# A change to a kernel

A Trainium2 kernel in Tile. Each change is traced through the code before it is run; then its result is given, and at the end why.

## The inputs

From the reference program:

~~~python
D_MODEL = 1024
BATCH = 1
SEQ = 128
DEPTH = 1
DEC_BATCH = 1
DEC_SEQ = 1024
PAST_LEN = 128
GRID_W = 64
HEAD_DIM = 64
N_HEADS = 4
ATTN_W = N_HEADS * 2 * HEAD_DIM
LRU_W = D_MODEL // 4
LRU_BLOCKS = 4
LRU_BW = LRU_W // LRU_BLOCKS
CONV_W = 4
FOURIER_W = D_MODEL // 4
FOURIER_GROUPS = 4
FOURIER_GW = FOURIER_W // FOURIER_GROUPS
MIX_W = ATTN_W + LRU_W + FOURIER_W
IN_W = 3 * ATTN_W + 2 * LRU_W + FOURIER_W
FFN_HIDDEN = -(-8 * D_MODEL // (3 * 256)) * 256
ROPE_BASE = 10000.0
RG_C = 8.0
Q_BLOCK = 128
EPS = 1e-6
kernel_name = "hybrid_diff_lru_fourier_prefix_dit_step"
_drawn_inputs = setup_inputs
def setup_inputs(seed: int = 0) -> dict:
    key = jax.random.key(seed)
    ks = jax.random.split(key, 26)
    f32 = jnp.float32
    D = D_MODEL
    def nrm(k, shape, s=1.0):
        return jax.random.normal(k, shape, f32) * s
    a_c = jax.random.uniform(ks[23], (DEPTH, 2, LRU_W), f32, minval=0.9, maxval=0.999)
    s = a_c ** (1.0 / RG_C)
    lru_lambda = jnp.log(s) - jnp.log1p(-s)
    return {
        'x_prompt': nrm(ks[0], (BATCH, SEQ, D)),
        'x_sample': nrm(ks[1], (DEC_BATCH, DEC_SEQ, D)),
        'cache_k': nrm(ks[2], (DEC_BATCH, DEPTH, PAST_LEN, N_HEADS, 2, HEAD_DIM)),
        'cache_v': nrm(ks[3], (DEC_BATCH, DEPTH, PAST_LEN, N_HEADS, 2 * HEAD_DIM)),
        'state_lru': nrm(ks[4], (DEC_BATCH, DEPTH, 2, LRU_W), 0.5),
        'c': nrm(ks[5], (DEC_BATCH, D)),
        'c_ctx': nrm(ks[6], (D,)),
        'w_mod': nrm(ks[7], (DEPTH, D, 6 * D), 0.5 * D ** -0.5),
        'b_mod': nrm(ks[8], (DEPTH, 6 * D), 0.01),
        'g_pre_mix': 1.0 + nrm(ks[9], (DEPTH, D), 0.05),
        'g_post_mix': 1.0 + nrm(ks[10], (DEPTH, D), 0.05),
        'g_pre_ffn': 1.0 + nrm(ks[11], (DEPTH, D), 0.05),
        'g_post_ffn': 1.0 + nrm(ks[12], (DEPTH, D), 0.05),
        'w_in': nrm(ks[13], (DEPTH, D, IN_W), D ** -0.5),
        'w_out': nrm(ks[14], (DEPTH, MIX_W, D), MIX_W ** -0.5),
        'w_lambda': nrm(ks[15], (DEPTH, 4, HEAD_DIM), 0.1),
        'g_subln': 1.0 + nrm(ks[16], (DEPTH, 2 * HEAD_DIM), 0.05),
        'conv_w': nrm(ks[17], (DEPTH, CONV_W, LRU_W), CONV_W ** -0.5),
        'conv_b': nrm(ks[18], (DEPTH, LRU_W), 0.01),
        'lru_wa': nrm(ks[19], (DEPTH, 2, LRU_BLOCKS, LRU_BW, LRU_BW), LRU_BW ** -0.5),
        'lru_ba': nrm(ks[20], (DEPTH, 2, LRU_W), 0.01),
        'lru_wx': nrm(ks[21], (DEPTH, 2, LRU_BLOCKS, LRU_BW, LRU_BW), LRU_BW ** -0.5),
        'lru_bx': nrm(ks[22], (DEPTH, 2, LRU_W), 0.01),
        'lru_lambda': lru_lambda,
        'w_gate_up': nrm(ks[24], (DEPTH, D, 2 * FFN_HIDDEN), D ** -0.5),
        'w_down': nrm(ks[25], (DEPTH, FFN_HIDDEN, D), FFN_HIDDEN ** -0.5),
    }
def setup_inputs(seed=0):
    import zlib
    import numpy as np
    out = dict(_drawn_inputs(seed))
    spreads = {}
    factors = {'cache_k': 6.989,
     'cache_v': 5.817,
     'state_lru': 4.466,
     'g_post_mix': 3.618,
     'g_pre_ffn': 2.936,
     'g_post_ffn': 4.088,
     'w_lambda': 2.893,
     'g_subln': 6.435,
     'lru_ba': 46.308,
     'lru_bx': 8.0}
    for name, (base, spread) in spreads.items():
        noise = np.random.default_rng([zlib.crc32(name.encode()), seed]).standard_normal(out[name].shape)
        drawn = base * np.exp(spread * noise) if base else spread * noise
        out[name] = __import__('jax').numpy.asarray(drawn.astype(out[name].dtype))
    for name, factor in factors.items():
        out[name] = (out[name] * factor).astype(out[name].dtype)
    return out
~~~

## The kernel

This version passes the check below. Parts that the changes do not touch are left out, as marked.

~~~python
import math
from collections import deque
import numpy as np
import concourse.bass as bass
import concourse.tile as tile
from concourse import mybir
F32 = mybir.dt.float32
F32R = mybir.dt.float32r
AF = mybir.ActivationFunctionType
OP = mybir.AluOpType
AX = mybir.AxisListType
PSUM = bass.MemoryType.PSUM
P = 128
D = 1024
NL = 1024
NP = 128
T = NL + NP
NT = T // P
KT = D // P
CW = 384
NCH = T // CW
HID = 2816
NJ = HID // P
# ... lines 24 to 30 left out
UNITS = [("xf", 0, 0), ("xf", 1, 0), ("k", 0, 0), ("k", 0, 1), ("k", 1, 0), ("k", 1, 1),
         ("q", 0, 0), ("q", 0, 1), ("xr", 0, 0), ("gr", 0, 0), ("xr", 1, 0), ("gr", 1, 0),
         ("q", 1, 0), ("q", 1, 1)]
_BASE = {"xr": 1536, "gr": 1792, "xf": 2048}
# ... lines 35 to 43 left out
def _tables():
# ... lines 45 to 49 left out
    t["dft_l"] = cs.reshape(2, 4, P, 512).transpose(2, 0, 1, 3)
# ... lines 51 to 53 left out
    for b in range(2):
        s = slice(b * 64, b * 64 + 64)
# ... lines 56 to 68 left out
    ang = (rc[:, None, :] * inv[None, :, None]).astype(f32).reshape(32, NL)
# ... lines 70 to 73 left out
def _layout(inp):
    a = {k: np.asarray(v) for k, v in inp.items()}
    o = {}
    o["x"] = np.concatenate([a["x_sample"][0], a["x_prompt"][0]], 0)
    r = np.arange(P)
    cols = []
    for kind, u, p in UNITS:
        if kind in _BASE:
            cols.append(_BASE[kind] + u * P + r)
        else:
            cols.append((512 if kind == "k" else 0) + (4 * u + r // 32) * 64
                        + ((r % 32) // 16) * 32 + p * 16 + r % 16)
    w = a["w_in"][0]
    wu = w[:, np.concatenate(cols)].reshape(KT, P, 14, P).transpose(2, 1, 0, 3)
# ... lines 88 to 95 stand in the diff
    o["w_mod1"] = wm[:, 2048:]
    col = lambda v: v.reshape(-1, P).T
    vec = [col(a["b_mod"][0]), col(a["g_pre_mix"][0]), col(a["g_post_mix"][0]),
           col(a["g_pre_ffn"][0]), col(a["g_post_ffn"][0]), col(a["g_subln"][0]),
           a["conv_w"][0].reshape(4, 2, P).transpose(2, 1, 0).reshape(P, 8),
           col(a["conv_b"][0]), col(a["lru_ba"][0]), col(a["lru_bx"][0]),
           col(a["lru_lambda"][0]), col(a["state_lru"][0, 0]),
           np.stack([a["c"][0].reshape(KT, P), a["c_ctx"].reshape(KT, P)], 2)
           .transpose(1, 0, 2).reshape(P, 16)]
    o["vec"] = np.concatenate(vec, 1)
    bd = np.zeros((P, 2, 2, 2, P), np.float32)
    for gi, n in enumerate(("lru_wa", "lru_wx")):
        for u in range(2):
            for b in range(2):
                s = slice(b * 64, b * 64 + 64)
                bd[s, :, gi, u, s] = a[n][0, :, 2 * u + b].transpose(1, 0, 2)
    o["lru_w"] = bd
    ck = a["cache_k"][0, 0].reshape(P, 8, 2, 2, 16).transpose(3, 2, 4, 1, 0).reshape(64, 8, P)
    o["cache_kt"] = np.concatenate([ck, ck], 0)
    o["cache_v"] = a["cache_v"][0, 0].reshape(P, 512)
    o["w_lambda"] = a["w_lambda"][0].reshape(1, 256)
# ... lines 117 to 119 left out
_OUTS = {"y": (T, D), "new_k": (P, 512), "new_v": (P, 512), "new_h": (2, 256)}
def _body(tc, nc, A):
    PE, ACT, DVE, POOL, SP = nc.tensor, nc.scalar, nc.vector, nc.gpsimd, nc.sync
    def pool(name, bufs=1, side="left", space=None, **kw):
        if space is not None:
            kw["space"] = space
        return tc.alloc_tile_pool(name=name, bufs=bufs, side=side, **kw)
# ... lines 127 to 129 left out
    def copy(eng, out, in_):
        if eng is ACT:
            ACT.activation(out, in_, AF.Copy)
        else:
            eng.tensor_copy(out, in_)
    def lo(out, x, hi, eng=DVE):
        eng.tensor_tensor(out, x, hi.bitcast(F32), op=OP.subtract)
    def rstd(out, ssq, n, eps_ap=None):
        POOL.tensor_scalar(out, ssq, 1.0 / n, EPS if eps_ap is None else eps_ap,
                           op0=OP.mult, op1=OP.add)
        POOL.tensor_tensor(out, out, mhalf[:, :out.shape[1]], op=OP.pow)
    def mm3(out, wh, wl, xh, xl, first, last):
        PE.matmul(out, wh, xl, start=first, stop=False)
        PE.matmul(out, wh, xh, start=False, stop=False)
        PE.matmul(out, wl, xh, start=False, stop=last)
    QH = tc.dram_tile([512, T], F32, name="QH")
    QL = tc.dram_tile([512, T], F32, name="QL")
    KH = tc.dram_tile([512, T], F32, name="KH")
    KL = tc.dram_tile([512, T], F32, name="KL")
    VS = tc.dram_tile([T, 512], F32, name="VS")
# ... lines 150 to 155 stand in the diff
    ident = cp.tile([P, P], F32, name="ident")
    mhalf = cp.tile([P, 16], F32, name="mhalf")
    M = cp.tile([P, 2, 48], F32, name="M")
    S1 = cp.tile([P, 2, KT], F32, name="S1")
    S2 = cp.tile([P, 2, KT], F32, name="S2")
    nlam = cp.tile([P, 1], F32, name="nlam")
    gsub = cp.tile([P, 1], F32, name="gsub")
    cm = cp.tile([P, KT, 32], F32, name="cm")
    V = {k: vec[:, s:e] for k, (s, e) in _V.items()}
    hp = pool("h")
    hh = hp.tile([P, KT, T], F32R, name="hh")
    hl = hp.tile([P, KT, T], F32R, name="hl")
    wp = pool("win")
    st = pool("startup")
    fw = pool("xf", side="right")
    xft = [fw.tile([P, T], F32, name=f"xft{u}") for u in range(2)]
    mm = pool("mm", bufs=2, space=PSUM)
    ax = pool("aux", bufs=1, space=PSUM, side="right")
# ... lines 174 to 176 left out
    def load_x(t):
        n, i = divmod(t, 3)
        if i == 0:
            xch[n] = st.tile([P, 3, D], F32, name=f"x{n}", tag="x", bufs=4)
        xts[t] = xch[n][:, i]
        SP.dma_start(xts[t], A["x"][t * P:(t + 1) * P])
    def load_raw(i):
        raws[i] = wp.tile([P, D], F32, name=f"raw{i}", tag="raw", bufs=2)
        SP.dma_start(raws[i], A["w_in_u"][i])
    def split_w(i):
        w = wp.tile([P, 2, KT, P], F32R, name=f"w{i}", tag="w", bufs=4)
        r = raws.pop(i).rearrange("p (k c) -> p k c", c=P)
        copy(ACT, w[:, 0], r)
        lo(w[:, 1], r, w[:, 0])
        wsl[i] = w
    def mod_mm(bank, w, k):
        n = w.shape[1] // 4
# ... lines 194 to 196 left out
    def mod_rows(bank, pl, name, w):
        rows = pl.tile([P, 512], F32, name=f"rows{name}", tag="rows", bufs=1)
        copy(DVE, rows[:, :w], bank[:, :w])
        return rows
    def mod_cols(rows, name, c0, w, tag):
# ... lines 202 to 206 left out
        cs = slice(c0 // P, c0 // P + 4 * nb)
        bm = V["b_mod"][:, cs].rearrange("p (j b) -> p j b", b=nb)
        for r in range(2):
            DVE.tensor_tensor(M[:, r, cs].rearrange("p (j b) -> p j b", b=nb),
                              bv[:, :, :, r], bm, op=OP.add)
    LD, LM = 3, 1
    SP.dma_start(vec, A["vec"])
    SP.dma_start(ident, A["ident"])
    POOL.memset(mhalf, -0.5)
    POOL.memset(cm, 0.0)
    ACT.activation(cm[:, :, 0:2], V["cond"].rearrange("p (k r) -> p k r", r=2), AF.Silu)
    wm = {}
    def load_wm0(s):
        for q in range(4):
            t = wm[s, q] = st.tile([P, 2, 2, 256], F32, name=f"wm{s}{q}", tag="wm", bufs=6)
            SP.dma_start(t.rearrange("p k g c -> p (k g c)"),
                         A["w_mod0"][s, :, D * q:D * (q + 1)])
# ... lines 224 to 232 left out
    ssx = st.tile([P, NT], F32, name="ssx")
    rsx = st.tile([P, NT], F32, name="rsx")
    junk = hh[:, KT - 1, 0:D]
    def norm_x(t):
        c = slice(t, t + 1)
        ACT.activation(junk, xts[t], AF.Square, accum_out=ssx[:, c])
        rstd(rsx[:, c], ssx[:, c], D)
        DVE.tensor_scalar(xts[t], xts[t], rsx[:, c], None, op0=OP.mult)
    def turn_x(n, k0, k1, eng):
# ... lines 242 to 246 left out
        if k0 == 0:
            xT[n] = st.tile([P, KT, CW], F32, name=f"xT{n}", tag="x", bufs=4)
        copy(eng, xT[n][:, k0:k1], b[:, :k1 - k0, :CW])
    def modulate(n, k):
        u = st.tile([P, CW], F32, name=f"u{n}_{k}", tag="u", bufs=3)
        c0 = n * CW
        for a, b, r in ([(0, CW, 0)] if n < 2 else [(0, 256, 0), (256, CW, 1)]):
            s, h = S1[:, r, k:k + 1], M[:, r, k:k + 1]
            x = xT[n][:, k, a:b]
            ACT.activation(hh[:, k, c0 + a:c0 + b], x, AF.Identity, scale=s, bias=h)
            DVE.tensor_scalar(u[:, a:b], x, s, h, op0=OP.mult, op1=OP.add)
        lo(hl[:, k, c0:c0 + CW], u, hh[:, k, c0:c0 + CW], POOL if (n + 2 * k) % 6 == 1 else DVE)
    rows0 = {}
    def mod0_mm(s):
        bank = aux(f"mod0{s}", "a")
        for k in range(KT):
            w = wm.pop((s, k // 2)) if k % 2 else wm[s, k // 2]
# ... lines 264 to 268 left out
        copy(DVE, rows0[s], bank[:, :P])
    def mod0_cols(s):
        bt = aux(f"modt0{s}", "b")
        PE.transpose(bt[:, :P], rows0.pop(s), ident)
        ks = slice(2 * s, 2 * s + 2)
        v = lambda x: x.rearrange("p (g k) -> p g k", g=2)[:, :, ks]
        bv = bt[:, :P].rearrange("p (g j q) -> p g j q", g=2, j=2)
        for r in range(2):
            DVE.tensor_tensor(v(M[:, r, 0:16]), bv[:, :, :, r], v(V["b_mod"][:, 0:16]), op=OP.add)
            DVE.scalar_tensor_tensor(S1[:, r, ks], M[:, r, 8 + 2 * s:10 + 2 * s], 1.0,
                                     V["g_pre_mix"][:, ks], op0=OP.add, op1=OP.mult)
# ... lines 280 to 300 left out
    for i, (n, k) in enumerate(steps):
        if i + LD < len(steps):
            modulate(*steps[i + LD])
        for u in range(2):
            mm3(psu[u][:, n, :CW], wsl[u][:, 0, k], wsl[u][:, 1, k],
                hh[:, k, n * CW:(n + 1) * CW], hl[:, k, n * CW:(n + 1) * CW],
# ... lines 307 to 319 left out
    src = A["w_lambda"]
    SP.dma_start(wl.rearrange("p a b -> p (a b)"),
                 bass.AP(tensor=src.tensor, offset=src.offset, ap=[[0, P], [1, 256]]))
    pr = st.tile([P, 2, 64], F32, name="pr")
    for i in range(2):
        DVE.tensor_tensor(pr[:, i], wl[:, 2 * i], wl[:, 2 * i + 1], op=OP.mult)
    dt = st.tile([P, 2], F32, name="dt")
    DVE.tensor_reduce(dt, pr, axis=AX.X, op=OP.add)
    ACT.activation(dt, dt, AF.Exp)
    DVE.tensor_tensor(nlam, dt[:, 1:2], dt[:, 0:1], op=OP.subtract)
    DVE.tensor_scalar(nlam, nlam, LI, None, op0=OP.subtract)
    DVE.tensor_scalar(gsub, V["g_subln"], 1.0 - LI, None, op0=OP.mult)
    def mod_gen(mb):
        w = {}
        def load(i):
            s, k = divmod(i, KT)
            w[i] = mb.tile([P, D], F32, name=f"wmb{i}", tag="wmb", bufs=3)
            SP.dma_start(w[i], A["w_mod1"][k * P:(k + 1) * P, s * D:(s + 1) * D])
        for i in range(2):
            load(i)
        for _ in range(4):
            yield
        for s in range(4):
            bank = aux(f"modb{s}", "b")
            for k in range(KT):
# ... lines 345 to 347 left out
                mod_mm(bank, w.pop(i), k)
# ... lines 349 to 351 left out
            mod_cols(rows, f"b{s}", 2048 + s * D, 256, "b")
            yield
        for r in range(2):
            DVE.scalar_tensor_tensor(S2[:, r], M[:, r, 32:40], 1.0, V["g_pre_ffn"],
                                     op0=OP.add, op1=OP.mult)
        DVE.tensor_scalar(S2, S2, math.sqrt(D), None, op0=OP.mult)
        gt = mb.tile([P, 2, 2, KT], F32, name="gt")
        for g, (kk, n) in enumerate(((16, "g_post_mix"), (40, "g_post_ffn"))):
# ... lines 360 to 370 left out
    def store_mix(stage, k, src, parts=3):
# ... lines 372 to 397 left out
        for _ in range(5):
# ... lines 399 to 460 left out
    def lru_consts(f):
# ... lines 462 to 464 left out
        tmp = f.tile([P, 4], F32, name="sptmp")
        ACT.activation(tmp, V["lam"], AF.Exp, scale=-1.0)
        ACT.activation(tmp, tmp, AF.Ln, bias=1.0)
# ... lines 468 to 473 left out
        while not all(n in lru for n in names):
            yield 0.3
    def lru_gates(f, lw):
        for u in range(2):
# ... lines 478 to 492 left out
            for d in range(2):
# ... lines 494 to 498 left out
                for gi, (dst, bn) in enumerate(((i_, "bx"), (r, "ba"))):
                    for n in range(3):
# ... lines 501 to 503 left out
                        ACT.activation(dst[:, n * LCH:(n + 1) * LCH], b[:, :LCH], AF.Sigmoid,
                                       bias=V[bn][:, cc])
# ... lines 506 to 591 left out
    class Queue:
        def __init__(self, wait):
            self.wait, self.ready, self.items = wait, 0.0, deque()
        def step(self):
            while self.items:
                try:
                    return next(self.items[0]) or self.wait
# ... lines 599 to 615 left out
        while any(q.items for q in ql):
            tick(1.0)
    P_ = {}
    def evac(i, ps):
        kind, u, p = UNITS[i]
        src = ps[:, :, :CW]
# ... lines 622 to 676 left out
            r = wp.tile([P, 4, 256], F32, name=f"vr{half}{q}", tag="raw", bufs=2)
# ... lines 678 to 682 left out
    for i in range(2, NU):
        ps = mm.tile([P, 3, 512], F32, name=f"pu{i}", tag="mm")
# ... lines 685 to 700 left out
        v = kv.tile([P, 10, P], F32, name=f"av{h}", tag="av", bufs=2)
        hs = slice(h * P, (h + 1) * P)
        for half, src in ((0, KH), (1, KL)):
# ... lines 704 to 714 left out
    def load_q(h, c):
        q = kv.tile([P, 2, 2, CW], F32R, name=f"qs{h}{c}", tag="qs", bufs=2)
        hs = slice(h * P, (h + 1) * P)
        for half, (s0, s1) in ((0, (QH, QL)), (1, (QL, QH))):
            ps_ = slice(64 * half, 64 * half + 64)
            for st_, src in ((0, s0), (1, s1)):
                s = src[hs].rearrange("(m d) t -> d m t", m=2)
                rdma(SP, q[ps_, st_], s[:, :, c * CW:(c + 1) * CW])
        qsl[h, c] = q
    ckh = {}
    def cache_hi(h):
        ckh[h] = kv.tile([P, 2, P], F32R, name=f"ckh{h}", tag="ckh", bufs=1)
        copy(ACT, ckh[h], heads[h][2])
    def cache_lo(h):
        ks, v, ck = heads[h]
        copy(DVE, ks[0:64, :, NL:NL + P], ckh[h][0:64].bitcast(F32))
        lo(ks[64:128, :, NL:NL + P], ck[64:128], ckh[h][64:128])
    mm.release()
    vp = pool("vps", bufs=6, space=PSUM, reuse_waits="tile")
    load_v(1)
    def v_tile(half, t, b):
        cs = slice(256 * half, 256 * half + 256)
        ts_ = slice(t * P, (t + 1) * P)
        b = b[:, :256]
        for k in range(KT):
            mm3(b, hh[:, k, ts_], hl[:, k, ts_], vw[half][0][:, k], vw[half][1][:, k],
                k == 0, k == KT - 1)
            yield k
        if half:
            vs = vst[:, t % 8]
        else:
            vs = (kq["nk"][:, 256 * (t % 2):256 * (t % 2) + 256] if t % 4 > 1 else
                  wp.tile([P, D], F32, name=f"vs{t}", tag="raw", bufs=2)[:, :256])
        copy(ACT, vs, b)
        SP.dma_start(VS[ts_, cs], vs)
        if t == NT - 1:
            SP.dma_start(A["new_v"][:, cs], vs)
    for t in range(NT):
# ... lines 753 to 757 left out
    P_["lru"].release()
    P_["res"].release()
    P_["kq"].release()
    vp.release()
    kv = pool("kv", side="right", reuse_waits="tile")
    aw = pool("aw", side="right")
    sc = pool("sc", bufs=2, space=PSUM, reuse_waits="tile")
    vst = wp.tile([P, 8, 256], F32, name="vst", tag="w", bufs=4)
    def v_second():
        for t in range(NT):
            yield from v_tile(1, t, aux(f"v1{t}", "ab"[t % 2]))
    vgen = v_second()
    def v_steps(n):
        for _ in range(n):
            next(vgen, None)
    def load_wo(k):
        wor[k] = al.tile([P, D], F32, name=f"wor{k}", tag="wor", bufs=2)
        SP.dma_start(wor[k], A["w_out"][k * P:(k + 1) * P])
    def split_wo(k, n):
        c = slice(512 * n, 512 * n + 512)
        copy(ACT, woh[:, k, c], wor[k][:, c])
    def split_wo_lo(k, n):
        c = slice(512 * n, 512 * n + 512)
        lo(wol[:, k, c], wor[k][:, c], woh[:, k, c])
    LEAD, VS1, VS2, VS3, V1, V2 = 3, 3, 2, 3, 8, 44
    units = [(h, t) for h in range(NH) for t in range(NT)]
    N = len(units)
    U = {}
    def scores(n, m, part=(0, 3)):
        h, t = units[n]
        ks = heads[h][0]
        c, i = divmod(t, 3)
        q = qsl[h, c]
        lat = t < 8
        w, nb, k0 = (CW, 3, 0) if lat else (P, 1, NL + P)
# ... lines 793 to 804 left out
        DVE.tensor_reduce(nm, s, axis=AX.XY, op=OP.max, negate=True)
        U[n]["s", m] = (s, nm, nb * w)
    def expo(n, m):
# ... lines 808 to 810 left out
        ACT.activation(p[:, :w].rearrange("p (n c) -> p n c", n=s.shape[1]), s, AF.Exp,
                       bias=nm, accum_out=ss)
        U[n]["p", m] = (p, ss)
    def coef(n):
# ... lines 815 to 817 left out
        DVE.scalar_tensor_tensor(c, c, nlam, d["p", 0][1], op0=OP.mult, op1=OP.mult)
        d["c"] = c
    def weights(n, eng):
# ... lines 821 to 824 left out
        if eng is DVE:
            DVE.scalar_tensor_tensor(w[:, :nk], p1, d["c"], p0, op0=OP.mult, op1=OP.add)
        else:
            POOL.tensor_scalar(w[:, :nk], p1, d["c"], 1.0, op0=OP.mult, op1=OP.mult)
            POOL.tensor_tensor(w[:, :nk], w[:, :nk], p0, op=OP.add)
        d["w"] = w
    def tgroup(n, g, eng, extra=None):
# ... lines 832 to 837 left out
        if extra is not None:
            PE.transpose(b[:, CW:], U[extra]["on"], ident)
        th = aw.tile([P, CW], F32, name=f"th{n}{g}", tag="wth", bufs=6)
        copy(eng, th[:, :kn * P], b[:, :kn * P])
# ... lines 842 to 854 left out
    def ocopy(n):
        o = aw.tile([P, P], F32, name=f"ob{n}", tag="ob", bufs=3)
        copy(ACT, o, U[n]["o"])
        U[n]["o"] = o
    def osquare(n):
        d = U[n]
        o = d["o"]
        jk = aw.tile([P, P], F32, name=f"jk{n}", tag="jk", bufs=1)
        so = aw.tile([P, 1], F32, name=f"so{n}", tag="so", bufs=4)
        ACT.activation(jk, o, AF.Square, accum_out=so)
        d["so"] = so
    def oscale1(n):
# ... lines 867 to 869 left out
        POOL.tensor_scalar(e0, s0, EPS, s0, op0=OP.mult, op1=OP.mult)
        rstd(d["so"], d["so"], P, e0)
    def oscale2(n):
        d = U[n]
        on = aw.tile([P, P], F32, name=f"on{n}", tag="on", bufs=3)
        DVE.tensor_scalar(on, d["o"], d["so"], None, op0=OP.mult)
        d["on"] = on
    stg = {}
    def finish_hi(n, ps):
        h, t = units[n]
        c, i = divmod(t, 3)
        if i == 0:
            stg[h, c] = (al.tile([P, CW], F32R, name=f"mxh{n}", tag="mxh", bufs=2),
                         al.tile([P, CW], F32R, name=f"mxl{n}", tag="mxl", bufs=2))
        s = slice(i * P, (i + 1) * P)
        ACT.activation(stg[h, c][0][:, s], ps, AF.Copy, scale=gsub)
    def finish_lo(n, ps):
        h, t = units[n]
        c, i = divmod(t, 3)
        mh, ml = stg[h, c]
        s = slice(i * P, (i + 1) * P)
        DVE.scalar_tensor_tensor(ml[:, s], ps, gsub, mh[:, s].bitcast(F32),
                                 op0=OP.mult, op1=OP.subtract)
        if i == 2:
            for dst, t_ in ((MH, mh), (ML, ml)):
                rdma(SP, dst[h * P:(h + 1) * P, c * CW:(c + 1) * CW], t_)
        del U[n]
    mt, xt = {}, {}
    def load_mix(t, ks=((0, KT),)):
        if t not in mt:
            mt[t] = [mx.tile([P, KT, P], F32R, name=f"mt{n}{t}", tag=f"mt{n}", bufs=2)
                     for n in "hl"]
        for k0, k1 in ks:
            for dst, src in zip(mt[t], (MH, ML)):
                rdma(SP, dst[:, k0:k1], src[k0 * P:k1 * P, t * P:(t + 1) * P]
                     .rearrange("(k p) t -> p k t", p=P))
    def load_x1in(t):
        xt[t] = mx.tile([P, D], F32, name=f"x1{t}", tag="x1", bufs=2)
        SP.dma_start(xt[t], A["x"][t * P:(t + 1) * P])
    KORD = [4, 5, 6, 7, 0, 1, 2, 3]
    def grow(dst, gi, r):
        s = GR[gi, 8 * r:8 * r + 8, :]
        SP.dma_start(dst, bass.AP(tensor=s.tensor, offset=s.offset, ap=[[0, P], [1, D]]))
    def oproj_mm(t, o):
        a, b = mt.pop(t)
        for n in range(2):
            c = slice(512 * n, 512 * n + 512)
            for ki, k in enumerate(KORD):
# ... lines 918 to 945 stand in the diff
    def op_gen():
        for t in range(NT):
            if t == 0:
                load_mix(1)
                load_x1in(1)
            opsum[t] = [op[t % 2].tile([P, 512], F32, name=f"op{t}{n}", tag=f"op{n}")
                        for n in range(2)]
            for ki, _ in enumerate(oproj_mm(t, opsum[t])):
                yield t, ki
    opg = op_gen()
    def has(n):
        return 0 <= n < N
# ... lines 958 to 966 left out
    for n in range(N + 7):
        a, t_, v, c = n, n - 3, n - 4, n - 6
        if n == LEAD:
            v_steps(NT * KT + 1)
            wp.release()
            hp.release()
            ax.release()
            wo = pool("wo")
            woh = wo.tile([P, KT, D], F32R, name="woh")
            wol = wo.tile([P, KT, D], F32R, name="wol")
            mx = pool("mx")
            al = pool("al")
            tp = pool("tp", bufs=1, space=PSUM, side="right")
            G1 = mx.tile([P, D], F32, name="G1")
            ovec = mx.tile([P, NT, 4], F32, name="ovec")
            grow(G1, 0, 0)
        if n == N - 2:
            load_mix(0, ((4, KT), (0, 3)))
        if n == N:
            load_mix(0, ((3, 4),))
            load_x1in(0)
            sc.release()
            dn = pool("dnps", bufs=2, space=PSUM)
            op = [pool(f"op{i}", space=PSUM) for i in range(2)]
# ... lines 991 to 1013 left out
        if N < n < N + 7:
            next(opg)
# ... lines 1016 to 1021 left out
        if has(n - 1):
            coef(n - 1)
            if not on_dve:
                weights(n - 1, POOL)
# ... lines 1026 to 1033 left out
        elif has(c) and not has(t_):
            bt = tp.tile([P, 512], F32, name=f"tl{n}", tag="tp")
            PE.transpose(bt[:, CW:], U[c]["on"], ident)
        if has(c):
            finish_hi(c, bt[:, CW:])
# ... lines 1039 to 1042 left out
        if N < n < N + 7:
            next(opg)
        if has(a):
            expo(a, 1)
        if has(c):
            finish_lo(c, bt[:, CW:])
        if has(v - 1):
            oscale2(v - 1)
        if has(n - 1) and on_dve:
            weights(n - 1, DVE)
        if 4 <= n < 28 and n % 3 != 2:
            split_wo((n - 4) // 3, 0 if n % 3 == 1 else 1)
        if 5 <= n < 29 and n % 3 != 0:
            split_wo_lo((n - 5) // 3, 0 if n % 3 == 2 else 1)
        if has(a) and units[a][1] == 6 and units[a][0] + 1 < NH:
            cache_hi(units[a][0] + 1)
        if has(a) and units[a][1] == 7 and units[a][0] + 1 < NH:
            cache_lo(units[a][0] + 1)
    tp.release()
# ... lines 1062 to 1241 stand in the diff
    fv = fin.tile([P, NT, 2], F32, name="fv")
    xr = {}
# ... lines 1244 to 1250 stand in the diff
        for n in range(2):
            DVE.scalar_tensor_tensor(x[:, n], fg.pop((t, n)), fv[:, t, 0:1], x[:, n],
                                     op0=OP.mult, op1=OP.add)
            if t == NT - 1:
# ... lines 1255 to 1280 stand in the diff
    import concourse.bacc as _bacc
    from concourse.bass_utils import run_bass_kernel_spmd as _run
    arrays = _layout(inputs)
    nc = _bacc.Bacc("TRN2", target_bir_lowering=False, num_devices=1)
    A = {}
    for n, a in arrays.items():
        A[n] = nc.dram_tensor("in_" + n, a.shape, mybir.dt.from_np(a.dtype), kind="ExternalInput").ap()
    for n, s in _OUTS.items():
        A[n] = nc.dram_tensor("out_" + n, s, F32, kind="ExternalOutput").ap()
    with tile.TileContext(nc) as tc:
        with tc.manual_schedule():
            _body(tc, nc, A)
    r = _run(nc, [{"in_" + n: a for n, a in arrays.items()}], core_ids=[0]).results[0]
    y = r["out_y"]
    return (y[NL:].reshape(1, NP, D), y[:NL].reshape(1, NL, D),
            r["out_new_k"].reshape(1, 1, NP, NH, 2, 64), r["out_new_v"].reshape(1, 1, NP, NH, 128),
            r["out_new_h"].reshape(1, 1, 2, 256))
~~~

## The check

Each version is built for the chip and then run in the instruction-level simulator with its race detector on. The run must end, and the outputs must be finite and agree with the reference within bounds. A version can fail by a data race, a semaphore race, a deadlock, NaN or inf, wrong values, a read of memory that it has not written, or a refusal by the build. The simulator fills memory that was never written with NaN and refuses most reads of bytes that still belong to an earlier tile. Tile gives a tile its slot at its first write; tiles of one tag take their slots in the order in which the code first writes them, while other ready work may be reordered; a deadlock over slots is found when the kernel is built.

## Change 1, to the kernel above

~~~diff
--- before.py
+++ after.py
@@ -88,8 +88,9 @@
     o["w_in_u"] = wu.reshape(14, P, D)
     o["w_in_v"] = w[:, 1024:1536].reshape(KT, P, 2, 256).transpose(2, 1, 0, 3).reshape(2, P, 2 * D)
     g = a["w_gate_up"][0].reshape(KT, P, 2, NJ, P).transpose(3, 2, 1, 0, 4)
-    o["w_gu"] = g.reshape(2 * NJ, P, D)
-    o["w_down"] = a["w_down"][0]
+    o["w_gu"] = g.reshape(NJ, 2, P, D).transpose(0, 2, 1, 3).reshape(NJ, P, 2 * D)
+    o["w_down"] = (a["w_down"][0].reshape(NJ // 2, 2, P, 2, 512).transpose(0, 3, 2, 1, 4)
+                   .reshape(NJ, P, D))
     o["w_out"] = a["w_out"][0]
     wm = a["w_mod"][0]
     o["w_mod0"] = wm[:, :2048].reshape(KT, P, 2, 4, 256).transpose(3, 1, 0, 2, 4).reshape(4, P, 4 * D)
@@ -150,6 +151,8 @@
     MH = tc.dram_tile([D, T], F32, name="MH")
     ML = tc.dram_tile([D, T], F32, name="ML")
     X1 = tc.dram_tile([T, D], F32, name="X1")
+    FS = tc.dram_tile([5, P, D], F32, name="FS")
+    H2B = tc.dram_tile([4, P, D], F32, name="H2B")
     GR = tc.dram_tile([2, 16, P], F32, name="GR")
     cp = pool("const")
     vec = cp.tile([P, NV], F32, name="vec")
@@ -918,28 +921,30 @@
                 mm3(o[n], a[:, k], b[:, k], woh[:, k, c], wol[:, k, c], ki == 0, ki == KT - 1)
                 if ki % 2:
                     yield
-    HA, HB, H0 = 5, 6, 2
     def rstd2(v):
         POOL.tensor_scalar(v[:, 0:1], v[:, 0:1], v[:, 1:2], D * EPS, op0=OP.add, op1=OP.add)
         POOL.tensor_tensor(v[:, 0:1], v[:, 0:1], mhalf[:, 0:1], op=OP.pow)
     otm = {}
     def oproj_sq(t, n):
         if n == 0:
-            otm[t] = mx.tile([P, 2, 512], F32, name=f"tm{t}", tag="tm", bufs=2)
+            otm[t] = mo.tile([P, 2, 512], F32, name=f"tm{t}", tag="tm", bufs=2)
         ACT.activation(otm[t][:, n], opsum[t][n], AF.Square, accum_out=ovec[:, t, n:n + 1])
-    def oproj_post(t):
+    def oproj_post1(t):
         o, tm, v = opsum.pop(t), otm[t], ovec[:, t]
         x = xt[t].rearrange("p (n c) -> p n c", c=512)
         rstd2(v)
-        if t == 8:
-            grow(G1, 0, 1)
         for n in range(2):
             DVE.scalar_tensor_tensor(tm[:, n], o[n], v[:, 0:1], G1[:, 512 * n:512 * n + 512],
                                      op0=OP.mult, op1=OP.mult)
             DVE.tensor_tensor(x[:, n], x[:, n], tm[:, n], op=OP.add)
             ACT.activation(tm[:, n], x[:, n], AF.Square, accum_out=v[:, 2 + n:3 + n])
-        SP.dma_start(X1[t * P:(t + 1) * P], xt[t])
+        if t == 7:
+            grow(G1, 0, 1)
+        (SP if t < NT - 1 else ACT).dma_start(X1[t * P:(t + 1) * P], xt[t])
         rstd2(v[:, 2:4])
+    def oproj_post2(t):
+        tm, v = otm[t], ovec[:, t]
+        x = xt[t].rearrange("p (n c) -> p n c", c=512)
         for n in range(2):
             DVE.tensor_scalar(tm[:, n], x[:, n], v[:, 2:3], None, op0=OP.mult)
     opsum = {}
@@ -1062,180 +1067,335 @@
     al.release()
     aw.release()
     kv.release()
+    PT, NS0, NS, HK, HK0, KO2, HQ = (5, 4), 4, 9, (7, 7), (2, 3), 5, 1
     ring = pool("ring", side="right")
-    h2 = pool("h2", side="right")
-    gh = h2.tile([P, KT, T], F32R, name="gh")
-    gl = h2.tile([P, KT, T], F32R, name="gl")
-    slots = [ring.tile([P, 2, KT, P], F32R, name=f"gu{i}") for i in range(2)]
-    graw = {}
-    def load_gu(i):
-        graw[i] = ring.tile([P, D], F32, name=f"gr{i}", tag="gr", bufs=2)
-        SP.dma_start(graw[i], A["w_gu"][i])
-    def split_gu(i):
-        w = slots[i % 2]
-        r = graw.pop(i).rearrange("p (k c) -> p k c", c=P)
-        copy(ACT, w[:, 0], r)
-        lo(w[:, 1], r, w[:, 0])
-    def h2_half(t, q):
-        r = 0 if t < 8 else 1
+    raw = [ring.tile([P, 2, D], F32, name="raw_gu0")]
+    t2, t3 = [ring.tile([P, 512], F32, name=n) for n in ("t2", "t3")]
+    slots = [ring.tile([P, 2, 512], F32R, name=f"gu{i}") for i in range(NS0)]
+    avp = pool("av", side="right", reuse_waits="tile")
+    AV = [[avp.tile([P, 7, 4, 64 * PT[0]], F32R, name=f"av0{h}") for h in range(2)]]
+    mo = pool("mo", side="right")
+    def load_gu(g):
+        SP.dma_start(raw[g % 2].rearrange("p a c -> p (a c)"), A["w_gu"][g % NJ])
+    PRODS = (0, 3, 1, 4, 6, 2, 5)
+    def weight_sums(g):
+        r = raw[g % 2]
+        POOL.tensor_tensor(t3, r[:, 1, 512:], r[:, 1, :512], op=OP.subtract)
+        POOL.tensor_tensor(t2, t3, r[:, 0, :512], op=OP.add)
+        POOL.tensor_tensor(r[:, 1, :512], r[:, 1, :512], r[:, 0, :512], op=OP.subtract)
+    def prep(q):
+        g, p = divmod(q, 7)
+        if g >= 2 * NJ:
+            return
+        r = raw[g % 2]
+        if q == 0:
+            weight_sums(0)
+        b11, b21, b12, b22 = r[:, 0, :512], r[:, 0, 512:], r[:, 1, :512], r[:, 1, 512:]
+        src = (b11, t2, b21, t3, b12, b21, b22)[p]
+        w = slots[q % NS]
+        copy(ACT, w[:, 0], src)
+        lo(w[:, 1], src, w[:, 0])
+        if p == 2:
+            POOL.tensor_tensor(b21, b21, t2, op=OP.subtract)
+        elif p == 5 and g + 1 < 2 * NJ:
+            weight_sums(g + 1)
+        elif p == 6 and g + 2 < 2 * NJ:
+            load_gu(g + 2)
+    def token_split(dst, u, i, vs, src):
+        c = slice(64 * i, 64 * i + 64)
+        copy(ACT, dst[0][:, vs, :, c], src)
+        lo(dst[1][:, vs, :, c], src, dst[0][:, vs, :, c])
+    def token_operands1(dst, u, i):
+        token_split(dst, u, i, slice(0, 2), u[:, 0:4:2])
+        token_split(dst, u, i, slice(2, 3), u[:, 3:4])
+        a11, a21, a12, a22 = [u[:, j] for j in range(4)]
+        POOL.tensor_tensor(a22, a21, a22, op=OP.add)
+        POOL.tensor_tensor(a21, a11, a21, op=OP.subtract)
+        POOL.tensor_tensor(a11, a22, a11, op=OP.subtract)
+        POOL.tensor_tensor(a12, a12, a11, op=OP.subtract)
+    def token_operands2(dst, u, i):
+        token_split(dst, u, i, slice(3, 7), u)
+    hu, hb = {}, {}
+    def h2_turn(t, q):
         tm = otm[t].rearrange("p n c -> p (n c)")
-        b = dn.tile([P, 512], F32, name=f"ot{t}{q}", tag="dn")
-        u = mx.tile([P, 4, P], F32, name=f"ou{t}{q}", tag="ou", bufs=1)
+        hb[t, q] = b = dn.tile([P, 512], F32, name=f"ot{t}{q}", tag="dn")
         for i in range(4):
             k = 4 * q + i
             PE.transpose(b[:, i * P:(i + 1) * P], tm[:, k * P:(k + 1) * P], ident)
+    def h2_mod(t, q):
+        r = 0 if t < 8 else 1
+        if q == 0:
+            hu[t] = mo.tile([P, 4, 4, 64], F32, name=f"ou{t}", tag="ou", bufs=1)
+        u, b = hu[t], hb.pop((t, q))
         for i in range(4):
             k = 4 * q + i
-            DVE.tensor_scalar(u[:, i], b[:, i * P:(i + 1) * P], S2[:, r, k:k + 1],
-                              M[:, r, 24 + k:25 + k], op0=OP.mult, op1=OP.add)
-        s = (slice(None), slice(4 * q, 4 * q + 4), slice(t * P, (t + 1) * P))
-        copy(ACT, gh[s], u)
-        lo(gl[s], u, gh[s])
-    H2 = {(2, H0): (0, 0), (2, H0 + 1): (0, 1)}
-    for t in range(2, NT):
-        H2[t, HA + (t == 2)] = (t - 1, 0)
-        H2[t, HB + (t == 2)] = (t - 1, 1)
+            o, x = u[:, 2 * q:2 * q + 2, i], b[:, i * P:(i + 1) * P].rearrange("p (h c) -> p h c", h=2)
+            if t == 8 or q == HQ:
+                ACT.activation(o, x, AF.Identity, scale=S2[:, r, k:k + 1],
+                               bias=M[:, r, 24 + k:25 + k])
+            else:
+                DVE.tensor_scalar(o, x, S2[:, r, k:k + 1], M[:, r, 24 + k:25 + k],
+                                  op0=OP.mult, op1=OP.add)
+    def h2_store(t):
+        SP.dma_start(H2B[t - PT[0]], hu[t].rearrange("p a k c -> p (a k c)"))
     load_mix(2)
     oproj_sq(0, 0)
     oproj_sq(0, 1)
-    oproj_post(0)
+    oproj_post1(0)
+    oproj_post2(0)
     load_x1in(2)
     oproj_sq(1, 0)
     for t, ki in opg:
         if ki == 6 and t + 2 < NT:
             load_mix(t + 2)
-        if (t, ki) in H2:
-            h2_half(*H2[t, ki])
         if t > 1 and ki == 3:
             oproj_sq(t, 0)
+            if t - 2 < PT[0] and t > 2:
+                token_operands2(AV[0], hu[t - 2], t - 2)
+        if t == 2 and ki in HK0:
+            h2_turn(0, HK0.index(ki))
+            if ki == HK0[1]:
+                h2_mod(0, 0)
+                h2_mod(0, 1)
+                token_operands1(AV[0], hu[0], 0)
+        if (t, ki) == (2, KO2):
+            token_operands2(AV[0], hu[0], 0)
+        for q in range(2):
+            if t > 1 and ki == HK[q]:
+                h2_turn(t - 1, q)
         if ki == 7:
             oproj_sq(t, 1)
-            oproj_post(t)
+            oproj_post1(t)
+            if t > 1:
+                h2_mod(t - 1, 0)
+                h2_mod(t - 1, 1)
+                if PT[0] <= t - 1 < 7:
+                    h2_store(t - 1)
+            oproj_post2(t)
+            if 1 < t <= PT[0]:
+                token_operands1(AV[0], hu[t - 1], t - 1)
             if t + 2 < NT:
                 load_x1in(t + 2)
         if t == 6 and ki == 0:
             load_gu(0)
-            load_gu(1)
-        if t == 7 and ki == 4:
-            split_gu(0)
-        if t == 8 and ki == 4:
-            split_gu(1)
-    def gu_mm(ps, i, k, n):
-        w = slots[i % 2]
-        c = slice(n * CW, (n + 1) * CW)
-        mm3(ps[:, n, :CW], w[:, 0, k], w[:, 1, k], gh[:, k, c], gl[:, k, c],
-            k == 0, k == KT - 1)
-    def gu_chunk(ps, i, n, hooks={}):
-        for k in range(KT):
-            gu_mm(ps, i, k, n)
-            if k in hooks:
-                hooks[k]()
+        if t >= 7 and ki in (2, 4) and 2 * (t - 7) + (ki == 4) < NS0:
+            prep(2 * (t - 7) + (ki == 4))
     op[1].release()
-    ga = pool("ga", bufs=1, space=PSUM, side="right", reuse_waits="tile")
-    ps0 = ga.tile([P, 3, 512], F32, name="g0", tag="ga")
-    gu_chunk(ps0, 0, 0)
-    gu_chunk(ps0, 0, 1, {7: lambda: h2_half(8, 0)})
-    op[0].release()
-    gb = pool("gb", bufs=1, space=PSUM)
-    ps1 = gb.tile([P, 3, 512], F32, name="g1", tag="gb")
-    gu_chunk(ps1, 1, 0, {1: lambda: h2_half(8, 1)})
-    gu_chunk(ps0, 0, 2)
-    load_gu(2)
-    load_gu(3)
-    gu_chunk(ps1, 1, 1, {1: lambda: split_gu(2)})
-    gu_chunk(ps1, 1, 2)
+    ga = pool("ga", space=PSUM, side="right", reuse_waits="tile")
     mx.release()
     wo.release()
-    fp = pool("ffn")
-    acc = fp.tile([P, NT, D], F32, name="acc")
-    dslot = [fp.tile([P, 2, D], F32R, name=f"dw{i}") for i in range(2)]
-    draw, hid, sil = {}, {}, {}
-    def load_d(j):
-        draw[j] = fp.tile([P, D], F32, name=f"dr{j}", tag="dr", bufs=2)
-        SP.dma_start(draw[j], A["w_down"][j * P:(j + 1) * P])
-    dw = {}
-    def split_d(j, w):
-        w = dw[j] = w.rearrange("p h (k c) -> p h k c", k=KT) if len(w.shape) == 3 else w
-        w = dw[j] = w.rearrange("p h k c -> p h (k c)")
-        r = draw.pop(j)
-        copy(ACT, w[:, 0], r)
-        lo(w[:, 1], r, w[:, 0])
-    def gu_unit(i, between=None):
-        if i < 2:
-            ps = (ps0, ps1)[i]
+    fp = pool("ffn", reuse_waits="tile")
+    slots += [fp.tile([P, 2, 512], F32R, name=f"gu{i}") for i in range(NS0, NS)]
+    raw.append(fp.tile([P, 2, D], F32, name="raw_gu1"))
+    load_gu(1)
+    h2_store(7)
+    draw, dwt, hid, acc, units_q = {}, {}, {}, {}, deque()
+    LEADQ = 7
+    def product(q):
+        g, p = divmod(q, 7)
+        a, w = PRODS[p], slots[q % NS]
+        ah, al_ = AV[g // NJ]
+        n = 64 * PT[g // NJ]
+        i = q % 6
+        b = (ga if i < 4 else gb).tile([P, 512], F32, name=f"g{q}", tag=f"g{i}")[:, :n]
+        for k in range(4):
+            c = slice(k * P, (k + 1) * P)
+            mm3(b, w[:, 0, c], w[:, 1, c], ah[:, a, k, :n], al_[:, a, k, :n], k == 0, k == 3)
+        return b
+    TMP, late = {}, []
+    def after(q, b):
+        g, p = divmod(q, 7)
+        n = 64 * PT[g // NJ]
+        def tmp(tag, new=False):
+            if new:
+                TMP[tag] = fp.tile([P, 64 * PT[0]], F32, name=f"{tag}{g}", tag=tag, bufs=1)
+            return flat(TMP[tag][:, :n])
+        def add(out, x):
+            DVE.tensor_tensor(out, flat(b), x, op=OP.add)
+        flat = lambda x: x.rearrange("p (t c) -> p t c", c=64)
+        half = lambda h: TMP["h"][:, :2 * n].rearrange("p (t h c) -> p t h c", h=2, c=64)[:, :, h]
+        if p == 0:
+            copy(ACT, tmp("s1", True), flat(b))
+        elif p == 1:
+            add(tmp("u2", True), tmp("s1"))
+        elif p == 2:
+            TMP["h"] = fp.tile([P, P * PT[0]], F32, name=f"hf{g}", tag="hf", bufs=1)
+            add(half(0), tmp("s1"))
+            ACT.activation(half(0), half(0), AF.Silu)
+        elif p == 3:
+            add(tmp("u3", True), tmp("u2"))
+        elif p == 4:
+            add(half(1), tmp("u3"))
+            add(tmp("u2"), tmp("u2"))
+        elif p == 5:
+            add(tmp("u3"), tmp("u3"))
+            ACT.activation(tmp("u3"), tmp("u3"), AF.Silu)
+            POOL.tensor_tensor(half(1), half(1), tmp("u3"), op=OP.mult)
         else:
-            ps = (ga, gb)[i % 2].tile([P, 3, 512], F32, name=f"g{i}", tag=("ga", "gb")[i % 2])
-            for k in range(KT):
-                for n in range(3):
-                    gu_mm(ps, i, k, n)
-                if k == 1 and i + 1 < 2 * NJ:
-                    split_gu(i + 1)
-                if k == 3 and 1 < i < 2 * NJ - 2:
-                    load_gu(i + 2)
-        j, up = divmod(i, 2)
-        src = ps[:, :, :CW]
-        if not up:
-            s = fp.tile([P, 3, CW], F32, name=f"sil{j}", tag="sil", bufs=1)
-            ACT.activation(s, src, AF.Silu)
-            sil[j] = s
+            add(tmp("u2"), tmp("u2"))
+            DVE.tensor_tensor(half(0), half(0), tmp("u2"), op=OP.mult)
+            h = TMP["h"][:, :2 * n]
+            hid[g] = fp.tile([P, 2, P * PT[0]], F32R, name=f"hd{g}", tag="hd", bufs=4)
+            copy(ACT, hid[g][:, 0, :2 * n], h)
+            late.append(lambda: lo(hid[g][:, 1, :2 * n], h, hid[g][:, 0, :2 * n]))
+    def load_d(i):
+        if i < 2 * NJ:
+            draw[i] = fp.tile([P, 2, 512], F32, name=f"dr{i}", tag="dr", bufs=2)
+            SP.dma_start(draw[i].rearrange("p a c -> p (a c)"), A["w_down"][i % NJ])
+    def split_d(i, w=None):
+        if i >= 2 * NJ:
+            return
+        if w is None:
+            w = fp.tile([P, 2, 2, 512], F32R, name=f"dw{i}", tag="dw", bufs=3)
+            w = [w[:, :, a] for a in range(2)]
+        r = draw.pop(i)
+        for a in range(2):
+            copy(ACT, w[a][:, 0], r[:, a])
+            lo(w[a][:, 1], r[:, a], w[a][:, 0], POOL if i % NJ < 2 else DVE)
+        dwt[i] = w
+        if i + 2 == NJ:
+            stage[0] = fp.tile([P, 4, 4, 64], F32, name="ub0", tag="dr", bufs=2)
+            load_stage(0)
         else:
-            s = sil.pop(j)
-            DVE.tensor_tensor(s, src, s, op=OP.mult)
-            a = fp.tile([P, T], F32R, name=f"hh{j}", tag="hdh", bufs=4)
-            b = fp.tile([P, T], F32R, name=f"hl{j}", tag="hdl", bufs=4)
-            sf = s.rearrange("p n c -> p (n c)")
-            if between is not None:
-                between()
-            copy(ACT, a, sf)
-            hid[j] = (a, b)
-            return lambda: lo(b, sf, a)
-    def down(js, first=False, later=None, post=None):
-        def mms(b, t, n, js_):
-            ts_, c = slice(t * P, (t + 1) * P), slice(512 * n, 512 * n + 512)
-            for j in js_:
-                a, l = hid[j]
-                w = dw[j]
-                mm3(b, a[:, ts_], l[:, ts_], w[:, 0, c], w[:, 1, c], j == js[0], j == js[-1])
-        for t in range(NT):
-            bs = [dn.tile([P, 512], F32, name=f"d{js[0]}_{t}{n}", tag="dn") for n in range(2)]
-            if t == 0 and len(js) > 2:
-                mms(bs[0], t, 0, js[:-1])
-                mms(bs[1], t, 1, js[:-1])
+            load_d(i + 2)
+    def down_mms(b, ip, js, t, n):
+        ts_ = slice(t * P, (t + 1) * P)
+        for j in js:
+            h = hid[NJ * ip + j]
+            w = dwt[NJ * ip + j // 2 * 2 + n][j % 2]
+            mm3(b, h[:, 0, ts_], h[:, 1, ts_], w[:, 0], w[:, 1], j == js[0], j == js[-1])
+    def down(ip, js, t, n, post=None):
+        b = dn.tile([P, 512], F32, name=f"d{ip}{js[0]}_{t}{n}", tag="dn")
+        down_mms(b, ip, js, t, n)
+        if js[0] == 0:
+            if n == 0:
+                acc[ip, t] = ac.tile([P, D], F32, name=f"acc{ip}{t}", tag=f"acc{t}", bufs=1)
+        o = acc[ip, t][:, 512 * n:512 * n + 512]
+        if js[0] == 0:
+            copy(ACT, o, b)
+        else:
+            DVE.tensor_tensor(o, b, o, op=OP.add)
+        if post is not None:
+            post(t, n)
+        elif ip == 0 and js[-1] == NJ - 1:
+            SP.dma_start(FS[t][:, 512 * n:512 * n + 512], o)
+    stage = {}
+    def load_stage(t):
+        SP.dma_start(stage[t].rearrange("p a k c -> p (a k c)"), H2B[t])
+    def start_pass_b():
+        nonlocal avp
+        avp.release()
+        avp = pool("avb", side="right", reuse_waits="tile")
+        AV.append([avp.tile([P, 7, 4, 64 * PT[1]], F32R, name=f"av1{h}") for h in range(2)])
+        G2 = avp.tile([P, D], F32, name="G2")
+        jk = avp.tile([P, 512], F32, name="fj")
+        fv = avp.tile([P, PT[0], 2], F32, name="fv")
+        stage[1] = G2.rearrange("p (a k c) -> p a k c", a=4, c=64)
+        for t in (2, 3):
+            stage[t] = avp.tile([P, 4, 4, 64], F32, name=f"ub{t}", tag="xr", bufs=2)
+        for t in range(1, 4):
+            load_stage(t)
+        for t in range(PT[1]):
+            token_operands1(AV[1], stage[t], t)
+            yield
+        yield
+        yield
+        for t in range(PT[1]):
+            token_operands2(AV[1], stage[t], t)
+            if t == 0:
+                load_d(NJ)
+            yield
+        yield True
+        grow(G2, 1, 0)
+        while units_q and units_q[0][1] == 0:
+            yield
+        for t in range(PT[0]):
+            a, x = [avp.tile([P, D], F32, name=f"{n}{t}", tag="xr", bufs=2) for n in ("fa", "xr")]
+            SP.dma_start(a, FS[t])
+            SP.dma_start(x, X1[t * P:(t + 1) * P])
+            for _ in range(4):
+                yield
+            for n in range(2):
+                ACT.activation(jk, a[:, 512 * n:512 * n + 512], AF.Square,
+                               accum_out=fv[:, t, n:n + 1])
+                POOL.tensor_tensor(a[:, 512 * n:512 * n + 512], a[:, 512 * n:512 * n + 512],
+                                   G2[:, 512 * n:512 * n + 512], op=OP.mult)
+                yield
+                yield
+            rstd2(fv[:, t])
+            yield
             for n in range(2):
                 c = slice(512 * n, 512 * n + 512)
-                mms(bs[n], t, n, js[-1:] if t == 0 and len(js) > 2 else js)
-                if first:
-                    copy(ACT, acc[:, t, c], bs[n])
-                else:
-                    DVE.tensor_tensor(acc[:, t, c], bs[n], acc[:, t, c], op=OP.add)
-                if post is not None:
-                    post(t, n)
-            if t == 1 and later is not None:
-                later()
+                DVE.scalar_tensor_tensor(x[:, c], a[:, c], fv[:, t, 0:1], x[:, c],
+                                         op0=OP.mult, op1=OP.add)
+                yield
+            SP.dma_start(A["y"][t * P:(t + 1) * P], x)
+            yield
     load_d(0)
     load_d(1)
-    NPAIR = NJ // 2
-    for pr in range(NPAIR):
-        last = pr == NPAIR - 1
-        gu_unit(4 * pr)
-        later = gu_unit(4 * pr + 1)
-        if pr and not last:
-            down((2 * pr - 2, 2 * pr - 1), pr == 1, later)
-        else:
-            later()
-        if pr:
-            load_d(2 * pr)
-            load_d(2 * pr + 1)
-        gu_unit(4 * pr + 2)
-        split_d(2 * pr, (slots if last else dslot)[0])
-        if last:
-            gu_unit(4 * pr + 3, lambda: split_d(2 * pr + 1, slots[1]))()
-        else:
-            later = gu_unit(4 * pr + 3)
-            split_d(2 * pr + 1, dslot[1])
-            later()
-    h2.release()
-    fin = pool("fin", side="right")
+    nprep, H8 = NS0, 4
+    extra = None
+    HOLD, KEEP = 10, 6
+    for g in range(2 * NJ):
+        ip, j = divmod(g, NJ)
+        nt = PT[ip]
+        if j % 2 == 0:
+            credit = 0.01
+        for p in range(7):
+            q = 7 * g + p
+            while nprep <= q + LEADQ:
+                prep(nprep)
+                nprep += 1
+            if q == 4:
+                op[0].release()
+                gb = pool("gb", space=PSUM, reuse_waits="tile")
+            b = product(q)
+            if q in (H8, H8 + 1):
+                h2_turn(8, q - H8)
+                h2_mod(8, q - H8)
+            if q == H8 + 1:
+                h2_store(8)
+                mo.release()
+                ac = pool("acc")
+            after(q, b)
+            if late and p == 0:
+                late.pop()()
+            if j % 2 and p in (2, 5) and (ip, j, p) != (0, NJ - 1, 5):
+                split_d(NJ * ip + j - 1 + (p == 5))
+            credit += 2 * nt / 14
+            if extra is not None:
+                if next(extra, 1):
+                    extra = None
+            if units_q and units_q[0][1] < ip and units_q[0][0] <= q:
+                down(*units_q.popleft()[1:])
+            while (units_q and units_q[0][1] == ip and credit >= 1 and units_q[0][0] <= q
+                   and (ip or j < NJ - 2 or len(units_q) > HOLD)):
+                down(*units_q.popleft()[1:])
+                credit -= 1
+        if j % 2 and j < NJ - 1:
+            for n in range(2):
+                for t in range(nt):
+                    units_q.append((q + 3, ip, (j - 1, j), t, n))
+        if j == NJ - 1 and ip == 0:
+            for n in range(2):
+                for t in range(nt):
+                    units_q.append((q + 3, ip, (j - 1, j), t, n))
+            extra = start_pass_b()
+            step = 0
+            while len(units_q) > KEEP or not step:
+                down(*units_q.popleft()[1:])
+                step += 1
+                if step == 2:
+                    late.pop()()
+                if step >= 2 and extra:
+                    if next(extra):
+                        ready = True
+                if step == 9:
+                    split_d(NJ - 1)
+            for i, u in enumerate(units_q):
+                units_q[i] = (q + 2 * i + 1,) + u[1:]
+    avp.release()
+    fin = pool("fin", side="right", reuse_waits="tile")
     G2 = [fin.tile([P, D], F32, name=f"G2{r}") for r in range(2)]
     for r in range(2):
         grow(G2[r], 1, r)
@@ -1244,7 +1404,7 @@
     def load_x1(t):
         xr[t] = fin.tile([P, D], F32, name=f"xr{t}", tag="xr", bufs=4)
         SP.dma_start(xr[t], X1[t * P:(t + 1) * P])
-    for t in range(4):
+    for t in range(PT[0], NT):
         load_x1(t)
     def out_tile(t):
         x = xr[t].rearrange("p (n c) -> p n c", c=512)
@@ -1255,26 +1415,30 @@
                 SP.dma_start(A["y"][t * P:(t + 1) * P, 512 * n:512 * n + 512], x[:, n])
         if t < NT - 1:
             SP.dma_start(A["y"][t * P:(t + 1) * P], xr[t])
-        if t + 4 < NT:
-            load_x1(t + 4)
     fg = {}
     def post(t, n):
-        c = slice(512 * n, 512 * n + 512)
+        o = acc[1, t][:, 512 * n:512 * n + 512]
+        t += PT[0]
         jk = fin.tile([P, 512], F32, name=f"fj{t}{n}", tag="fj", bufs=1)
-        ACT.activation(jk, acc[:, t, c], AF.Square, accum_out=fv[:, t, n:n + 1])
+        ACT.activation(jk, o, AF.Square, accum_out=fv[:, t, n:n + 1])
         g = fg[t, n] = fin.tile([P, 512], F32, name=f"fg{t}{n}", tag="fg", bufs=4)
-        DVE.tensor_tensor(g, acc[:, t, c], G2[0 if t < 8 else 1][:, c], op=OP.mult)
+        DVE.tensor_tensor(g, o, G2[0 if t < 8 else 1][:, 512 * n:512 * n + 512], op=OP.mult)
         if n:
             rstd2(fv[:, t])
-        elif t:
+        elif t > PT[0]:
             out_tile(t - 1)
-    down((NJ - 4, NJ - 3, NJ - 2, NJ - 1), post=post)
+    while units_q:
+        down(*units_q.popleft()[1:])
+    for t in range(PT[1]):
+        for n in range(2):
+            down(1, (NJ - 2, NJ - 1), t, n, post)
     out_tile(NT - 1)
     fin.release()
     ring.release()
     gb.release()
     dn.release()
     ga.release()
+    ac.release()
     fp.release()
     cp.release()
 def kernel(**inputs):
~~~

### Trace

1. The diff, hunk by hunk.
 - `w_gu` becomes NJ rows of [gate | up]; `w_down` is regrouped by pair, column half and parity.
 - DRAM tiles `FS` [5,P,D] and `H2B` [4,P,D] are new.
 - `tm` moves to pool `mo`, and `oproj_post` splits into `post1` and `post2`.
 - The FFN is rewritten: seven products per unit, two token passes (5 and 4 tiles), `AV`, nine `slots`, PSUM tags `g0`..`g5`, tags `hd` (4), `dw` (3), `dr` (2), a `late` list and a `units_q` queue.
 - The output tail uses `acc[1, t]` and calls `down(..., post)`.

2. Is the product algebra right? Row g of `w_gu` holds b11 (gate, k 0-3), b21 (gate, k 4-7), b12 (up, low) and b22 (up, high). `weight_sums` gives t3 = b22-b12, t2 = t3+b11 and b12 := b12-b11. At p=2, `b21 - t2` is the negated fourth sum. Tokens in `u` run a11, a21, a12, a22. `token_operands1` saves a11, a12, a22 as operands 0-2, then forms u3 = a21+a22, u1 = a11-a21, u0 = u3-a11 and u2 = a12-u0, which become operands 3-6. With `PRODS = (0, 3, 1, 4, 6, 2, 5)` the products are a11·b11, u0·t2, a12·b21, u1·t3, u3·(b12-b11), a22·(b21-t2) and u2·b22. `after` sums 0+2 into gate half 0, 0+1+3+4 into up half 1, 0+1+3+5 into gate half 1 and 0+1+4+6 into up half 0. These are the four blocks of the matrix product.

3. Does `w_down` match? Entry 2·pair+n holds [parity, 512], and `dwt[NJ * ip + j // 2 * 2 + n][j % 2]` reads that. It matches.

4. Tag `tm`, bufs=2: at (t, ki) = (2, 3), `oproj_sq(2, 0)` is written before `h2_turn(0, 1)`, the last reader of tm0, whose slot tm2 needs. Is that a cycle? ACT waits for PE transposes. Those need tm0, `ident` and a `dn` slot; ot00 and ot01 take the two `dn` slots from earlier work, so none of their inputs comes from ACT work behind `oproj_sq(2, 0)`. PE advances and frees tm0. No cycle.

5. `ou`, bufs=1. hu[0] is read by `token_operands2` at (2, 5) before hu[1] is written at (2, 7). hu[4] is read at (6, 3) before hu[5] at (6, 7). hu[7] is stored by `h2_store(7)` before hu[8] at q=4. The stores land in H2B[0..3], for t = 5..8.

6. Weight slots: before `product(q)` the highest prep is q+7. Slot (q+7)%9 was last read by product q-2, already issued. Preps 0-3 use the four ring slots, at (7,2), (7,4), (8,2), (8,4). Raw buffers reload at p=6, after b22 is split. t2 and t3 are rewritten at p=5, after their uses at p=2 and p=3.

7. Space, in bytes, against about 208 KiB.
 - The constants printed come to about 2688.
 - Projection phase: right 28672 (ring) + 71680 (AV) + 12288 (mo) = 112640; left 65536 (wo) + 28832 (mx). With constants, 209696.
 - FFN phase: fp is 20480 + 8192 + 3840 + 2560 + 20480 + 8192 + 24576 = 88320; ac 20480; right 100352. Total 211840.
 - Pass B's right side: 28672 + 57344 + 4096 + 2048 + 64 + 8192 = 100416. Total 211904.
 All fit, with about 900 bytes to spare, as far as the printed lines show.

8. PSUM: dn 2 + op0 2 + ga 4 = 8 banks. At q=4 op0 leaves and gb takes 2. Each matmul output is at most 512 fp32, one bank, as the Trainium skill's PSUM page requires.

9. Pass change at g=21. During j=20 and 21 the ten units of pair 9 are held, since `len(units_q) > HOLD` is false at 10. Ten more arrive, so the loop runs 14 steps to leave 6. `hd` holds 18..21 in its four slots. dw21 at step 9 reuses dw18, whose five units were done by step 5. `extra` is advanced 13 times (steps 2-14): 4 + 2 + 4 yields, `yield True`, then two in the `while units_q` wait. It is not exhausted. `grow(G2, 1, 0)` follows the last read of stage[1]. load_d(22) at step 8 follows the last read of ub0, and even if it waits for dr21's slot, split_d(21) needs nothing from it. The six remaining units run at q+1, q+3, .. q+11, before hd24 or acc[1, 0] is written.

10. Who writes the low half of each `hid[g]`? At p=6 `after` writes only the high half, `copy(ACT, hid[g][:, 0, :2 * n], h)`, and defers the other: `late.append(lambda: lo(hid[g][:, 1, :2 * n], h, ...))`. Two places drain it: `if late and p == 0: late.pop()()` in the product loop, and `late.pop()()` at step 2 inside `if j == NJ - 1 and ip == 0`.
 - First trip: g=0 appends at q=6; g=1, p=0 (q=7) pops; down units become ready at q = 13+3 = 16. Closed.
 - Middle trip: g=21 appends at q=153; step 2 pops. Pair 10's first unit is step 11. Closed.
 - Last trip: g=43 appends at q=307 with p=6. The p test is false, the loop ends, and the ip==0 block does not run since ip=1.

11. Does anything after the loop drain it? The lines in order: `avp.release()`, `fin`, the G2 loads, `fv`, `xr`, `load_x1`, `out_tile`, `fg`, `post`, `while units_q:`, then `down(1, (NJ - 2, NJ - 1), t, n, post)`. This stretch is wholly printed, and none calls `late.pop()`. The removed code called its `lo` closure at once for the last unit, with `gu_unit(4 * pr + 3, ...)()`; that call goes away with the block.

12. Does anything read those bytes? `down_mms` for j=21, ip=1 takes `h = hid[43]` and passes `h[:, 0, ts_], h[:, 1, ts_]` to `mm3`, whose first matmul uses `wh = h[:, 0]` and third uses `wl = h[:, 1]`. That third one reads `hid[43][:, 1]` for t=0..3, n=0..1. With bufs=4, tile hd43 takes a slot earlier `hd` tiles used, last hd39 in rotation. Only its high half is written under the new name; the low half still belongs to the old tile. This happens on every schedule.

13. Remaining tail: `fin` loads x1 tiles 5..8 into four slots, and `post` shifts t by 5. FS[0..4] needs 60 steps of `extra`, of the 154 products in pass B. These close.

14. Weighing: algebra, slots, banks and space close; the space margin is thin but positive. The certain fault is the undrained last `late` entry: the final pair's stationary low half is read without a write, so the simulator should refuse the read of bytes belonging to an earlier `hd` tile.

Verdict before the run: it reads memory that it has not written, or goes out of bounds (chance of passing: 4 in 100).

### Result

The version read memory that it had not written, or went out of bounds.

~~~text
RuntimeError: Attempt to read data for sbuf tensor hd43_14333 (id: 1339) accessed memory that's potentially conflicting with
  - hd39_13689 (line 1238, 
~~~

## Trying a fix

Step 10 found this fault: `late` keeps g=43's closure after the loop. Hence `hd43_14333` has no written low half, and the last `down` calls read bytes still belonging to `hd39_13689`, its predecessor among four `hd` slots. The message is cut inside line 1238's entry, which belongs to hd39.

~~~diff
--- before.py
+++ after.py
@@ -1428,4 +1428,5 @@
         elif t > PT[0]:
             out_tile(t - 1)
+    late.pop()()
     while units_q:
         down(*units_q.popleft()[1:])
~~~

The list holds exactly one entry after q=307, because g=43 appends it and every earlier entry was popped. Running it before the last `down` calls writes `hid[43][:, 1, :512]`, all that four token tiles read. It adds no tile or slot, and `hf` is not rewritten. The remaining risk is a fault in the output tail or wrong values that the refused read hid; the algebra and the slot counts make that unlikely. Chance of passing: 88 in 100.

The patched version passed the check.

The run confirms that draining the last entry closes the refused read and that the check finds no second fault behind it; it was not run on a chip. The patch cures the fault and keeps the whole change, with no slot, tile or wait beyond the missing write. Placed before `while units_q:`, the write precedes any unit left there. Directly before `for t in range(PT[1]):` would also satisfy the final pair, but no run tried it.

## Why change 1 failed

The rule comes from the stated check: for most reads, a tile's bytes must be written under its own name before they are read, whatever an earlier tile left in the slot. Before the change, each deferred `lo` was a returned closure that the same trip of the pair loop called, so none could outlive the loop.

By the code, a chip would add the earlier tile's residual in place of the right one to the last pair's sums: finite wrong low-order terms with no error. Their size against the bounds is not run.

The trace in hindsight. Steps 10 to 12 decided it and hold. Recounts agree: 211904 of about 212,800 bytes leaves about 900, the 14 steps of step 9 advance `extra` 13 times, and 5·12 = 60 steps of `extra` fit in 154 products. The failing run reports only the one read. The patched version keeps the algebra, the slot scheme, `LEADQ = 7` and `KEEP = 6`, and it passes; the run prints none of these counts. The byte total of step 7 still rests on printed lines.

To carry over. When a change defers a write into a list that a later loop iteration drains, follow the last iteration's entry to the loop's exit and check that something drains it before the tail reads those bytes.
